# A change to a kernel

A Trainium2 kernel in raw Bass. Each change is traced through the code before it is run; then its result is given, and at the end why.

## The inputs

From the reference program:

~~~python
D_MODEL = 2048
BATCH = 1
SEQ = 512
DEPTH = 1
N_MIXERS = 4
D_FF = 4 * D_MODEL
EPS = 1e-6
NEG = -1e30
FORCE = 1e30
CONV_WIDTH = 31
NSA_HEADS = 16
NSA_HEAD_DIM = D_MODEL // NSA_HEADS
NSA_KV_GROUPS = 4
NSA_HPG = NSA_HEADS // NSA_KV_GROUPS
CMP_BLOCK = 32
CMP_STRIDE = 16
SEL_BLOCK = 64
SEL_TOPK = 16
WINDOW = 512
NSA_Q_CHUNK = 32
POOL_WINDOWS = (2, 4, 8, 16)
POOL_GROUPS = len(POOL_WINDOWS)
POOL_GROUP_DIM = D_MODEL // POOL_GROUPS
MLA_HEADS = 16
MLA_NOPE_DIM = 128
MLA_ROPE_DIM = 64
MLA_V_DIM = 128
MLA_Q_RANK = 512
MLA_KV_RANK = 256
ROPE_THETA = 10000.0
MLA_Q_CHUNK = 128
N_USES = tuple((DEPTH - m + N_MIXERS - 1) // N_MIXERS for m in range(N_MIXERS))
kernel_name = "hybrid_conv_nsa_pool_mla_trunk"
~~~

The reference program's inputs, by name, type and shape:

~~~text
x: float32 [1, 512, 2048]
c: float32 [1, 2048]
ada_w: float32 [1, 2048, 12288]
ada_b: float32 [1, 12288]
norm1_g: float32 [1, 2048]
norm2_g: float32 [1, 2048]
mlp_w1: float32 [1, 2048, 8192]
mlp_w2: float32 [1, 8192, 2048]
final_g: float32 [2048]
conv_w_in: float32 [1, 2048, 4096]
conv_b_in: float32 [1, 4096]
conv_w_dw: float32 [1, 31, 2048]
conv_b_dw: float32 [1, 2048]
conv_ln_g: float32 [1, 2048]
conv_ln_b: float32 [1, 2048]
conv_w_out: float32 [1, 2048, 2048]
conv_b_out: float32 [1, 2048]
nsa_w_q: float32 [0, 2048, 2048]
nsa_w_kv_cmp: float32 [0, 2048, 1024]
nsa_w_kv_slc: float32 [0, 2048, 1024]
nsa_w_kv_win: float32 [0, 2048, 1024]
nsa_cmp_pe: float32 [0, 2, 32, 128]
nsa_cmp_w1: float32 [0, 2, 32, 128, 128]
nsa_cmp_w2: float32 [0, 2, 128, 128]
nsa_w_gate: float32 [0, 2048, 48]
nsa_b_gate: float32 [0, 48]
nsa_w_o: float32 [0, 2048, 2048]
pool_w: float32 [0, 4, 512, 512]
pool_b: float32 [0, 2048]
pool_scale: float32 [0, 2048]
mla_w_dq: float32 [0, 2048, 512]
mla_q_norm_g: float32 [0, 512]
mla_w_uq: float32 [0, 512, 3072]
mla_w_dkv: float32 [0, 2048, 320]
mla_kv_norm_g: float32 [0, 256]
mla_w_uk: float32 [0, 256, 2048]
mla_w_uv: float32 [0, 256, 2048]
mla_w_o: float32 [0, 2048, 2048]
~~~

## The kernel

This version passes the check below. Parts that the changes do not touch are left out, as marked.

~~~python
from contextlib import ExitStack
import numpy as np
import concourse.bass as bass
from concourse import mybir
F32 = mybir.dt.float32
F32R = mybir.dt.float32r
ALU = mybir.AluOpType
ACT = mybir.ActivationFunctionType
ET = mybir.EngineType
P = 128
D = 2048
T = 512
KC = D // P
FF = 4 * D
# ... lines 15 to 23 stand in the diff
RAW = 4
WS = 2
ADA0 = 32
ADA0_SLOTS = 4
ROW = 2 * T
A0, A1, B0, B1, C0, W2_0 = 0, 8, 32, 40, 48, 56
NUNITS = C0 + 2 * BLK * NBLK
# ... lines 31 to 45 stand in the diff
          ("ln_g", KC), ("ln_b", KC), ("b_out", KC), ("w_dw", KC * TAPS)]
COL, _n = {}, 0
for _name, _w in PARAMS:
# ... lines 49 to 51 left out
def trunk_kernel(nc, xT, c, w, ada, par, out):
    x_d = xT.rearrange("(k p) t -> p k t", p=P)
    out_d = out.rearrange("(k p) t -> p k t", p=P)
    with ExitStack() as ctx:
        def sb(name, shape, dt=F32, scope=ctx):
            wide = int(np.prod(shape[1:])) % T == 0
            return scope.enter_context(nc.sbuf_tensor(name, shape, dt, align_bytes=ROW if wide else 32))
        def sem(name):
            return ctx.enter_context(nc.semaphore(name))
        pr = sb("pr", [P, NPAR])
        mod = sb("mod", [P, ADA])
        modb = sb("modb", [P, ADA])
        b1p = sb("b1p", [P, 2 * KC])
        g1b = sb("g1b", [P, KC])
        st = sb("st", [P, 16])
# ... lines 67 to 74 stand in the diff
        raw = sb("raw", [P, RAW, U])
        whi = sb("whi", [P, WS, U], F32R)
        wlo = sb("wlo", [P, WS, U], F32R)
        rstd = sb("rstd", [P, T])
        quad = sb("quad", [P, 4 * T])
        ta, tb, sq, ssum = (quad[:, i * T:(i + 1) * T] for i in range(4))
        with ExitStack() as early:
            csb = sb("csb", [P, D], scope=early)
            adar = sb("adar", [P, 2, D], scope=early)
            sig = sb("sig", [P, T], scope=early)
            pacc = sb("pacc", [P, T], scope=early)
            s1 = sb("s1", [P, T], scope=early)
            s2 = sb("s2", [P, T], scope=early)
        dhi = sb("dhi", [P, BLK * T], F32R)
# ... lines 89 to 97 stand in the diff
            return ap.bitcast(F32)
        def ch(buf, k, lo=0, n=T):
            return buf[:, bass.ds(k * T + lo, n)]
        def col(name, k, n=1):
            return pr[:, bass.ds(COL[name] + k, n)]
        x_in = [sem(f"x_in{i}") for i in range(4)]
        xr_in = [sem(f"xr_in{i}") for i in range(4)]
        c_in, par_in = sem("c_in"), sem("par_in")
        raw_in = [sem(f"raw_in{i}") for i in range(RAW)]
        w0_in = [sem(f"w0_in{i}") for i in range(2)]
# ... lines 108 to 114 stand in the diff
        cs_ready = sem("cs_ready")
        whi_done = sem("whi_done")
# ... lines 117 to 123 stand in the diff
        row_done = sem("row_done")
        row_copied = sem("row_copied")
        scaled_done = sem("scaled_done")
# ... lines 127 to 134 left out
        dv = sem("dv")
        ac = sem("ac")
        hf_ready = sem("hf_ready")
# ... lines 138 to 144 stand in the diff
        diag_done = sem("diag_done")
        pe_taps_done = sem("pe_taps_done")
        ln_used = sem("ln_used")
        mean_in = sem("mean_in")
        mean_done = sem("mean_done")
        glu_done = sem("glu_done")
        conv_done = sem("conv_done")
# ... lines 152 to 169 left out
        def loop(eng, n0, n1):
            return nc.Fori(n0, n1, engines=(eng,))
# ... lines 172 to 175 left out
        def raw_slot(q):
            return raw[:, q % 2 if by_two(q) else q % RAW, :]
        def wait_raw(eng, q, off=0):
            if q < A1:
                eng.wait_ge(w0_in[q % 2], 16 * (q // 2 + 1))
            elif by_two(q):
                eng.wait_ge(w1_in[q % 2], 16 * ((q - B0 - 2) // 2 + 1))
# ... lines 183 to 213 stand in the diff
                sp.dma_start(raw[:, q % 2:q % 2 + 1, :], w[:, q:q + 1, :]).then_inc(w0_in[q % 2], 16)
# ... lines 215 to 222 stand in the diff
            sp.dma_start(csb[:], c.partition_broadcast(P)).then_inc(c_in, 16)
            load_ada0(0)
            load_x(0)
# ... lines 226 to 229 left out
            sp.dma_start(pr[:], par).then_inc(par_in, 16)
# ... lines 231 to 240 left out
            load_ada0(ADA0 - 2)
            load_ada0(ADA0 - 1)
            for q in (A1, A1 + 1):
                sp.wait_ge(wlo_done, q - 1)
# ... lines 245 to 254 stand in the diff
                             x_d[:, 4 * g:4 * g + 4, :]).then_inc(xr_in[g], 16)
            def load_unit_b(q):
# ... lines 257 to 280 stand in the diff
                if 1 <= j <= 4:
                    x_again(j - 1)
                for _ in range(ADA_B0[j]):
                    load_ada_b(a)
# ... lines 285 to 334 left out
        def _(pe):
# ... lines 336 to 373 left out
            def inner_unit(slot, bank, q, off=0):
# ... lines 375 to 379 left out
                for k in range(KC):
                    last = low(bank, slot, k, ch(hhi, k), k == KC - 1)
                last.then_inc(unit_done, 1)
            def token_sums(bank, col0, src, start):
                for j in range(T // P):
                    last = pe.matmul(ps[:, bank, col0 + j:col0 + j + 1], src[:, j * P:(j + 1) * P], ones[:],
                                     start=start and j == 0, stop=False, skip_group_check=True)
                return last
            def keep_busy(n, bank, seen):
                pe.wait_ge(whi_done, seen)
                for _ in range(n):
                    pe.matmul(ps[:, bank, :], whi[:, 0, 0:P], whi[:, 0, 0:T], start=True, stop=True,
                              skip_group_check=True)
            def spread(bank, col0):
                for j in range(T // P):
                    last = pe.matmul(ps[:, bank, j * P:(j + 1) * P], st[:, col0 + j:col0 + j + 1].to_broadcast([P, P]),
# ... lines 396 to 398 left out
            for k in range(KC):
                pe.wait_ge(xsq_done, k + 1)
                last = pe.matmul(ps[0:1, 6, :], ones[:], x_squares[k % 2][:], start=k == 0, stop=k == KC - 1,
                                 skip_group_check=True)
                last.then_inc(xsq_used, 1)
            pe.wait_ge(row_copied, 1)
            for j in range(T // P):
                last = pe.matmul(ps[:, 5, j:j + 1], ta[0:1, j * P:(j + 1) * P], ones[0:1, :], start=j == 0,
# ... lines 407 to 414 left out
            for s in range(2):
                pe.wait_ge(glu_done, s + 1)
                inner_unit(0, 2 * s, A1 + 2 * s)
                inner_unit(1, 2 * s + 1, A1 + 2 * s + 1)
            with loop(ET.PE, 1, 6) as i:
                for s in range(2):
# ... lines 421 to 440 stand in the diff
                pe.wait_ge(csq_done, c + 1)
                token_sums(2, 0, sig if c % 2 else sq, False).then_inc(ln_used, 1)
            pe.wait_ge(mean_done, 1)
# ... lines 444 to 461 left out
            def w2_unit(m, q, off=0, wait_hidden=None, split=False):
                pe.wait_ge(whi_done, off + (q + 1))
                for nn in range(2):
# ... lines 465 to 474 left out
                    for k in range(BLK):
                        last = low(bank, m % 2, 8 * nn + k, ch(dhi, k), k == BLK - 1)
# ... lines 477 to 519 left out
        def _(act):
            def split_hi(q, off=0):
                wait_raw(act, q, off)
                if q >= WS:
                    act.wait_ge(unit_done, q - WS + 1 + off)
                act.activation(whi[:, q % WS, :], raw_slot(q), ACT.Copy).then_inc(whi_done, 1)
# ... lines 526 to 537 left out
            def h_hi(k, n, src):
                act.wait_ge(hf_ready, n + 1)
                act.activation(ch(hhi, k), src[:], ACT.Copy).then_inc(hhi_done, 1)
# ... lines 541 to 553 left out
            def h_first(k):
# ... lines 555 to 558 left out
                act.activation(h32[k % 2][:], scaled0[k % 2][:], ACT.Identity, scale=modb[:, 2 * k:2 * k + 1],
                               bias=modb[:, 2 * k + 1:2 * k + 2]).then_inc(hf_ready, 1)
                h_hi(k, k, h32[k % 2])
            h_first(0)
            for k in range(1, KC):
                if k % 2:
                    split_hi((k + 1) // 2)
                h_first(k)
            act.wait_ge(par_in, 16)
            def sigmoid(c, bank, n):
# ... lines 569 to 651 stand in the diff
                    act.wait_ge(hf_ready, KC + k + 1)
                    if k >= 2:
                        act.wait_ge(hlo_done, KC + k - 1)
                    act.activation(silus[k % 2][:], normed[k % 2][:], ACT.Silu, scale=col("ln_g", k),
                                   bias=col("ln_b", k)).then_inc(ac, 1)
                if k:
                    act.wait_ge(ac, k)
                    act.activation(ch(hhi, k - 1), silus[(k - 1) % 2][:], ACT.Copy).then_inc(hhi_done, 1)
# ... lines 660 to 666 left out
            def gated(n, bank):
                if n:
                    act.wait_ge(x1_done, n)
                act.activation(sig[:], ps[:, bank, :], ACT.Identity, scale=modb[:, M_G1 + n:M_G1 + n + 1],
                               bias=g1b[:, n:n + 1]).then_inc(yg_done, 1)
# ... lines 672 to 687 left out
            for j in range(8):
# ... lines 689 to 692 left out
                act.wait_ge(unit_done, B1 + j + 1)
                gated(n, j % 2)
                if j < 7:
                    split_hi(B1 + j + 2)
# ... lines 697 to 709 stand in the diff
                act.activation(relus[j % 2][:], ps[:, bank, :], ACT.Relu).then_inc(relu_done, 1)
                act.wait_ge(relu_done, n + 1)
                act.activation(squares[j % 2][:], relus[j % 2][:], ACT.Square).then_inc(dsq_done, 1)
            def hidden_hi(j, off=0):
                act.wait_ge(dsq_done, j + 1 + off)
                act.activation(ch(dhi, j % BLK), squares[j % 2][:], ACT.Copy).then_inc(dhi_done, 1)
# ... lines 716 to 750 left out
            for m in range(BLK):
# ... lines 752 to 755 left out
                for n in (2 * m, 2 * m + 1):
# ... lines 757 to 759 left out
                    act.activation((ta if n % 2 else sq)[:], ch(xb, n), ACT.Square).then_inc(x2sq_done, 1)
                    act.wait_ge(x2sq_done, n + 1)
                    act.activation(ch(xb, n), ch(xb, n), ACT.Copy, scale=col("final_g", n)).then_inc(fg_done, 1)
# ... lines 763 to 769 stand in the diff
                dve.wait_ge(dv, steps[0])
            dve.memset(ones[:], 1.0).then_inc(ones_set, 1)
            dve.wait_ge(par_in, 16)
            dve.tensor_scalar(b1p[:, 0:KC], pr[:, COL["ada_b"]:COL["ada_b"] + 2 * KC:2], 1.0, None, ALU.add
                              ).then_inc(small, 1)
            dve.tensor_scalar(b1p[:, KC:2 * KC], col("ada_b", M_SC2, KC), 1.0, None, ALU.add).then_inc(small, 1)
# ... lines 776 to 778 left out
            def ada_reduce(a):
                wait_ada(dve, a)
                s = ada_slot(a)
                cs = csb if a < G2_LATE else quad
                dve.scalar_tensor_tensor(s, s, 1.0, cs[:], ALU.mult, ALU.mult,
                                         accum_out=mod[:, a:a + 1]).then_inc(ada_used, 1)
            def lo_part(k, n, src):
                dve.wait_ge(hhi_done, n + 1)
                dve.tensor_tensor(ch(hlo, k), src[:], f(ch(hhi, k)), ALU.subtract).then_inc(hlo_done, 1)
# ... lines 788 to 791 left out
            def split_lo(q, off=0):
                dve.wait_ge(whi_done, q + 1 + off)
                dve.tensor_tensor(wlo[:, q % WS, :], raw_slot(q), f(whi[:, q % WS, :]), ALU.subtract
                                  ).then_inc(wlo_done, 1)
            def add_squares(n, done, seen, src=sq):
                dve.wait_ge(seen, n + 1)
                if n == 0:
                    dve.tensor_copy(ssum[:], src[:]).then_inc(done, 1)
                else:
                    dve.wait_ge(done, n)
                    dve.tensor_tensor(ssum[:], ssum[:], src[:], ALU.add).then_inc(done, 1)
            dve.wait_ge(cs_ready, 1)
# ... lines 804 to 810 stand in the diff
            dve.wait_ge(rstd_done, 1)
            scale_x(0)
            for k in range(KC):
                if k < KC - 2:
                    ada_reduce(2 * k + 4)
                if k < KC - 1:
                    scale_x(k + 1)
                if k < KC - 2:
                    ada_reduce(2 * k + 5)
                lo_part(k, k, h32[k % 2])
# ... lines 821 to 895 stand in the diff
                        dve.wait_ge(hf_ready, KC + k - 1)
                    dve.tensor_tensor(scaled[k % 2][:], ch(xb, k), mu[:], ALU.subtract).then_inc(dv, 1)
                    steps[0] += 1
                if k >= 2:
                    lo_part(k - 2, KC + k - 2, silus[k % 2])
                if k < KC:
                    dve.wait_ge(dv, steps[0])
# ... lines 903 to 908 left out
                dve.tensor_tensor(modb[:, M_G1:M_G1 + KC], mod[:, M_G1:M_G1 + KC], col("ada_b", M_G1, KC), ALU.add
                                  ).then_inc(small, 1)
# ... lines 911 to 917 left out
            for j in range(8):
                if j:
                    split_lo(B0 + 1 + j)
                    for k in range(4 * j + 2, min(4 * j + 6, KC + 2)):
                        z(k)
                for _ in range(ADA_B0[j]):
                    ada_reduce(a)
# ... lines 925 to 931 stand in the diff
                dve.tensor_tensor(ch(xb, n), sig[:], ch(xb, n), ALU.add).then_inc(x1_done, 1)
            for n in range(8):
                x1(n)
                if n == 6:
                    split_lo(B1 + 1)
# ... lines 937 to 939 left out
            for j in range(8):
                for _ in range(ADA_B1[j]):
# ... lines 942 to 956 stand in the diff
                add_squares(7 + j, ss1_done, x1sq_done)
            add_squares(15, ss1_done, x1sq_done)
            dve.wait_ge(small, SMALL_G1 + 3)
# ... lines 960 to 1001 stand in the diff
                dve.tensor_tensor(ch(dlo, j % BLK), squares[j % 2][:], f(ch(dhi, j % BLK)), ALU.subtract).then_inc(dlo_done, 1)
            def x2_half(n):
                dve.scalar_tensor_tensor(ch(xb, n), ps[:, 4 + n % 4, :], modb[:, M_G2 + n:M_G2 + n + 1], ch(xb, n),
                                         ALU.mult, ALU.add).then_inc(x2_done, 1)
# ... lines 1006 to 1019 left out
            def hidden_block(b):
                for j in range(BLK):
                    hidden_lo(BLK + j, 8 * b)
                    split_lo(W2_0 + BLK + j + 2, 16 * b)
            dve.wait_ge(cs_ready, 2)
            for m in range(BLK):
# ... lines 1026 to 1033 stand in the diff
                    ada_reduce(a)
                    ada_reduce(a + 1)
                    a += 2
                    gate2(a - 2, a).then_inc(small, 1)
            assert a == ADA
            hidden_block(0)
            with loop(ET.DVE, 1, NBLK - 1) as b:
                for m in range(BLK):
                    dve.wait_ge(unit_done, 16 * b + (W2_0 + m + 1))
# ... lines 1043 to 1064 left out
            for n in range(FIN_POOL):
                dve.tensor_tensor(ch(xb, n), ch(xb, n), ps[:, 1, :], ALU.mult).then_inc(fin_dve, 1)
        @block.gpsimd
        def _(pool):
            def split_lo(q, off=0):
                pool.wait_ge(whi_done, q + 1 + off)
# ... lines 1071 to 1077 stand in the diff
                pool.wait_ge(s2_done, c + 1)
                pool.tensor_tensor(s2[:], s2[:], sq[:], ALU.add).then_inc(s2_done, 1)
            pool.memset(ident[:], 0.0).then_inc(ident_clear, 1)
            pool.wait_ge(ident_clear, 1)
            pool.affine_select(out=ident[:], in_=ident[:], compare_op=ALU.not_equal, fill=1.0, base=0,
                               pattern=[[-1, P]], channel_multiplier=1).then_inc(ident_set, 1)
            pool.memset(s1[:], 0.0).then_inc(s1_done, 1)
            pool.memset(s2[:], 0.0).then_inc(s2_done, 1)
            pool.wait_ge(small, 2)
            for k in range(KC):
                pool.wait_ge(ada_used, 2 * k + 2)
                pool.tensor_tensor(modb[:, 2 * k:2 * k + 1], mod[:, 2 * k:2 * k + 1], b1p[:, k:k + 1], ALU.add
                                   ).then_inc(mod_sum, 1)
                pool.tensor_tensor(modb[:, 2 * k + 1:2 * k + 2], mod[:, 2 * k + 1:2 * k + 2],
                                   col("ada_b", 2 * k + 1), ALU.add).then_inc(small, 1)
                pool.wait_ge(mod_sum, k + 1)
                pool.tensor_tensor(modb[:, 2 * k:2 * k + 1], modb[:, 2 * k:2 * k + 1], col("norm1_g", k), ALU.mult
# ... lines 1095 to 1141 stand in the diff
                pool.tensor_tensor(ch(xb, n), ch(xb, n), rstd[:], ALU.mult).then_inc(fin_pool, 1)
def _tiles(m, rows, cols):
    t = m.reshape(m.shape[0] // P, P, m.shape[1] // P, P)[rows][:, :, cols]
    return t.transpose(1, 0, 2, 3).reshape(P, -1)
def _units(w_in, w_out, w1, w2):
    every = list(range(KC))
# ... lines 1148 to 1166 left out
def kernel(x, c, ada_w, ada_b, norm1_g, norm2_g, mlp_w1, mlp_w2, final_g, conv_w_in, conv_b_in, conv_w_dw,
# ... lines 1168 to 1176 left out
    ada = np.ascontiguousarray(np.asarray(ada_w)[0].T.reshape(ADA, P, D)[order])
# ... lines 1178 to 1195 left out
~~~

## The check

Each version is built for the chip and then run in the instruction-level simulator with its race detector on. The run must end, and the outputs must be finite and agree with the reference within bounds. A version can fail by a data race, a semaphore race, a deadlock, NaN or inf, wrong values, a read of memory that it has not written, or a refusal by the build. The simulator fills memory that was never written with NaN and refuses most reads of bytes that still belong to an earlier tile.

## Change 1, to the kernel above

~~~diff
--- before.py
+++ after.py
@@ -15,9 +15,10 @@
 BLK = 8
 NBLK = FF // P // BLK
 TAPS = 31
-SIDE = (28, 27, 26, 25)
-CHAIN = 26
-PE_TAPS = 12
+BEGIN = (29, 28)
+SIDE = (30, 27, 26, 25, 24, 23)
+SIDE_LAST = 5
+PE_TAPS = 10
 EPS = 1e-6
 TILES = 16
 U = TILES * P
@@ -31,15 +32,20 @@
 LO_POOL = B0 + 2
 M_G1, M_SC2, M_SH2, M_G2 = 2 * KC, 3 * KC, 4 * KC, 5 * KC
 ADA = 6 * KC
-ADA_A1 = 12
-ADA_B0, ADA_B1, ADA_C0 = (0, 0, 1, 1, 2, 3, 3, 3), (0, 2, 3, 3, 3, 3, 2, 0), (3, 3, 0, 2, 2, 0, 0, 0)
-ADA_B = 2 * KC + ADA_A1
-ADA_C = ADA_B + 1 + sum(ADA_B0) + sum(ADA_B1)
+ADA_LN = 3
+ADA_B0, ADA_B1, ADA_C0 = (0, 0, 1, 1, 3, 3, 3, 3), (0, 2, 3, 3, 3, 3, 3, 2), (2, 2, 2, 2, 2, 2, 1, 1)
+ADA_B = 2 * KC
+ADA_C = ADA_B + ADA_LN + sum(ADA_B0) + sum(ADA_B1)
 G2_LATE = ADA_C + sum(ADA_C0)
 SH2_EARLY = ADA_C - M_SH2
 STREAM2 = W2_0 + BLK
 HIDDEN_ORDER = (4, 5, 0, 1, 2, 3, 6, 7)
 LATE = 14
+HALVES = 24
+SIDE_AT = {0: 1, 2: 2, 3: 3, 5: 4, 6: 5, 8: 6, 9: 7, 11: 8, 12: 9, 14: 10, 15: 11, 17: 12, 19: 13, 21: 14}
+SQUARE_AT = {1: 0, 4: 1, 5: 2, 7: 3, 8: 4, 10: 5, 11: 6, 13: 7, 14: 8, 16: 9, 17: 10, 19: 11, 20: 12, 22: 13}
+GLU_AT = {1: (4, 6), 2: (5, 14), 3: (6, 22), 5: (7, 3), 6: (8, 10), 7: (9, 16), 8: (10, 22), 10: (11, 8),
+          11: (12, 15), 12: (13, 20)}
 FIN_POOL = 11
 SMALL_G1 = 2 * KC + 4
 PARAMS = [("ada_b", ADA), ("norm1_g", KC), ("norm2_g", KC), ("final_g", KC), ("b_in", 2 * KC), ("b_dw", KC),
@@ -67,8 +73,6 @@
         ones = sb("ones", [P, 1])
         ident = sb("ident", [P, P])
         dump = sb("dump", [P, 1])
-        with ExitStack() as between:
-            diags = sb("diags", [P, 2 * PE_TAPS * P], scope=between)
         hhi = sb("hhi", [P, KC * T], F32R)
         xb = sb("xb", [P, KC * T])
         hlo = sb("hlo", [P, KC * T], F32R)
@@ -89,9 +93,13 @@
         dlo = sb("dlo", [P, BLK * T], F32R)
         ps = ctx.enter_context(nc.psum_tensor("ps", [P, 8, T], F32))
         mu = ssum
+        diags = adar[:, 1, 0:PE_TAPS * P]
+        side_sum = (pacc[:], tb)
+        products = (ta, ssum, rstd[:], adar[:, 0, 0:T], adar[:, 0, T:2 * T])
         scaled0, h32 = (ta, ssum), (tb, sq)
         x_squares = (sig, pacc)
         scaled, normed, silus = (ta, s1), (tb, s2), (sq, pacc)
+        normed2 = (ta, s1, tb, s2)
         relus, squares = (ta, tb), (sq, ssum)
         first_squares = (ta, tb, sq, ssum)
         def f(ap):
@@ -108,7 +116,6 @@
         w1_in = [sem(f"w1_in{i}") for i in range(2)]
         adab_in = [sem(f"adab_in{i}") for i in range(ADA0_SLOTS)]
         g2_in = [sem(f"g2_in{i}") for i in range(2)]
-        ada_in = [sem(f"ada_in{i}") for i in range(2)]
         ada0_in = [sem(f"ada0_in{i}") for i in range(ADA0_SLOTS)]
         out_done = sem("out_done")
         ones_set, ident_clear, ident_set = sem("ones_set"), sem("ident_clear"), sem("ident_set")
@@ -117,7 +124,6 @@
         wlo_done = sem("wlo_done")
         unit_done = sem("unit_done")
         bank_done = sem("bank_done")
-        ada_mul = sem("ada_mul")
         ada_used = sem("ada_used")
         small = sem("small")
         mod_sum = sem("mod_sum")
@@ -138,7 +144,7 @@
         hhi_done = sem("hhi_done")
         hlo_done = sem("hlo_done")
         sig_done = sem("sig_done")
-        tb_clear = sem("tb_clear")
+        acc_clear = sem("acc_clear")
         side_mul = sem("side_mul")
         side_add = sem("side_add")
         acc_set = sem("acc_set")
@@ -183,31 +189,26 @@
             else:
                 n = (q - A1) // RAW if q < B0 + 2 else (q - STREAM2) // RAW + (7 if q % RAW < 2 else 6)
                 eng.wait_ge(raw_in[q % RAW], 16 * (n + 1) + (16 // RAW) * off)
+        def home(a):
+            return a % 4 if a < ADA_B else (a + 2) % 4 if a < G2_LATE else 2 + a % 2
         def ada_slot(a):
-            if a >= G2_LATE:
-                return raw[:, 2 + a % 2, :]
-            if 2 * KC <= a < ADA_B:
-                return adar[:, a % 2, :]
-            return adar[:, a % 4, :] if a % 4 < 2 else raw[:, a % 4, :]
-        def wait_ada(eng, a, off=0):
-            if a < 2 * KC:
-                eng.wait_ge(ada0_in[a % 4], 16 * (a // 4 + 1))
-            elif a < ADA_B:
-                eng.wait_ge(ada_in[a % 2], 16 * ((a - ADA0) // 2 + 1) + 8 * off)
+            return adar[:, home(a), :] if home(a) < 2 else raw[:, home(a), :]
+        def wait_ada(eng, a):
+            if a < ADA_B:
+                eng.wait_ge(ada0_in[home(a)], 16 * (a // 4 + 1))
             elif a < G2_LATE:
-                eng.wait_ge(adab_in[a % 4], 16 * ((a - ADA_B) // 4 + 1))
+                eng.wait_ge(adab_in[home(a)], 16 * ((a - ADA_B) // 4 + 1))
             else:
                 eng.wait_ge(g2_in[a % 2], 16 * ((a - G2_LATE) // 2 + 1))
+        def adds_until(c):
+            return (len(SIDE) - 1) * c
+        SIDE_ADDS = adds_until(KC - 1) + SIDE_LAST - 1
         @block.sync
         def _(sp):
             def load_unit(q, off=0):
                 sp.wait_ge(wlo_done, q - RAW + 1 + off)
                 sp.dma_start(raw[:, q % RAW:q % RAW + 1, :], w[:, bass.ds(q + off, 1), :]
                              ).then_inc(raw_in[q % RAW], 16)
-            def load_ada(a, off=0):
-                sp.wait_ge(ada_used, a - 1 + off)
-                sp.dma_start(adar[:, a % 2:a % 2 + 1, :], ada[:, bass.ds(a + off, 1), :]
-                             ).then_inc(ada_in[a % 2], 16)
             def load_unit0(q):
                 if q >= 2:
                     sp.wait_ge(wlo_done, q - 1)
@@ -215,8 +216,8 @@
             def load_ada0(a):
                 if a >= ADA0_SLOTS:
                     sp.wait_ge(ada_used, a - ADA0_SLOTS + 1)
-                home = adar if a % 4 < 2 else raw
-                sp.dma_start(home[:, a % 4:a % 4 + 1, :], ada[:, a:a + 1, :]).then_inc(ada0_in[a % 4], 16)
+                buf, n = adar if home(a) < 2 else raw, home(a)
+                sp.dma_start(buf[:, n:n + 1, :], ada[:, a:a + 1, :]).then_inc(ada0_in[n], 16)
             def load_x(i):
                 sp.dma_start(xb[:, 4 * i * T:4 * (i + 1) * T].rearrange("p (k t) -> p k t", t=T),
                              x_d[:, 4 * i:4 * i + 4, :]).then_inc(x_in[i], 16)
@@ -245,10 +246,8 @@
                 sp.dma_start(raw[:, q % RAW:q % RAW + 1, :], w[:, q:q + 1, :]).then_inc(raw_in[q % RAW], 16)
             sp.wait_ge(ada_used, ADA0)
             with loop(ET.SP, 0, 6) as i:
-                for s in range(2):
-                    load_unit(A1 + 2 + 2 * s, 4 * i)
-                    load_unit(A1 + 3 + 2 * s, 4 * i)
-                    load_ada(2 * KC + s, 2 * i)
+                for q in range(RAW):
+                    load_unit(A1 + 2 + q, 4 * i)
             def x_again(g):
                 sp.wait_ge(hf_ready, KC + 4 * g + 4)
                 sp.dma_start(xb[:, 4 * g * T:4 * (g + 1) * T].rearrange("p (k t) -> p k t", t=T),
@@ -257,24 +256,27 @@
                 sp.wait_ge(wlo_done, q - 1)
                 sp.dma_start(raw[:, q % 2:q % 2 + 1, :], w[:, q:q + 1, :]).then_inc(w1_in[q % 2], 16)
             def load_ada_b(a):
-                if a % 4 >= 2 and a < ADA_B + 4:
-                    sp.wait_ge(wlo_done, B0 - 3 + a % 4)
+                if a < ADA_B + 2:
+                    sp.wait_ge(wlo_done, B0 - 1 + a - ADA_B)
+                elif a == ADA_B + 2:
+                    sp.wait_ge(side_add, SIDE_ADDS)
+                elif a == ADA_B + 3:
+                    sp.wait_ge(pe_taps_done, 1)
                 else:
-                    sp.wait_ge(ada_used, a - 1 if a < ADA_B + 2 else a - 3)
-                home = adar if a % 4 < 2 else raw
-                sp.dma_start(home[:, a % 4:a % 4 + 1, :], ada[:, a:a + 1, :]).then_inc(adab_in[a % 4], 16)
+                    sp.wait_ge(ada_used, a - 3)
+                buf, n = adar if home(a) < 2 else raw, home(a)
+                sp.dma_start(buf[:, n:n + 1, :], ada[:, a:a + 1, :]).then_inc(adab_in[n], 16)
             def load_g2(a):
                 sp.wait_ge(ada_used, a - 1)
                 sp.dma_start(raw[:, 2 + a % 2:3 + a % 2, :], ada[:, a:a + 1, :]).then_inc(g2_in[a % 2], 16)
-            assert ADA_B % 4 == 0 and G2_LATE % 4 == 0
-            load_ada_b(ADA_B + 2)
+            assert ADA_B % 4 == 0 and G2_LATE % 2 == 0
             load_ada_b(ADA_B)
-            load_ada_b(ADA_B + 3)
+            load_ada_b(ADA_B + 1)
             load_unit_b(B0 + 2)
             load_unit_b(B0 + 3)
-            load_ada_b(ADA_B + 1)
-            load_ada_b(ADA_B + 4)
-            a = ADA_B + 5
+            for a in range(ADA_B + 2, ADA_B + ADA_LN + 4):
+                load_ada_b(a)
+            a = ADA_B + ADA_LN + 4
             for j in range(8):
                 if j:
                     load_unit_b(B0 + 3 + j)
@@ -421,20 +423,19 @@
                     pe.wait_ge(glu_done, 2 * i + (3 + s))
                     inner_unit(0, 2 * s, A1 + 2 * s, 4 * i)
                     inner_unit(1, 2 * s + 1, A1 + 2 * s + 1, 4 * i)
-            for n, c in enumerate((KC - 2, KC - 1)):
-                pe.wait_ge(glu_done, c + 1)
-                for j in range(PE_TAPS - 1, -1, -1):
-                    back, d = TAPS - 1 - j, n * PE_TAPS + j
-                    pe.wait_ge(diag_done, n * PE_TAPS + PE_TAPS - j)
-                    last = pe.matmul(ps[:, 1 + 2 * n, back:T], diags[:, d * P:(d + 1) * P], ch(xb, c, 0, T - back),
-                                     start=j == PE_TAPS - 1, stop=False, skip_group_check=True)
-                last.then_inc(pe_taps_done, 1)
             pe.wait_ge(s1_done, LATE + 1)
             token_sums(0, 0, s1, True)
             pe.wait_ge(s2_done, LATE + 1)
+            pe.wait_ge(glu_done, KC)
             token_sums(2, 0, s2, True)
+            pe.wait_ge(diag_done, PE_TAPS)
+            for j in range(PE_TAPS - 1, -1, -1):
+                back = TAPS - 1 - j
+                last = pe.matmul(ps[:, 3, back:T], diags[:, j * P:(j + 1) * P], ch(xb, KC - 1, 0, T - back),
+                                 start=j == PE_TAPS - 1, stop=False, skip_group_check=True)
+            last.then_inc(pe_taps_done, 1)
             for c in range(LATE, KC):
-                pe.wait_ge(conv_done, c + 2)
+                pe.wait_ge(conv_done, c + 1)
                 last = token_sums(0, 0, ch(xb, c), False)
                 if c == KC - 1:
                     last.then_inc(mean_in, 1)
@@ -569,83 +570,67 @@
                 act.wait_ge(glu_done, n)
                 act.activation(sig[:], ps[:, bank, :], ACT.Sigmoid, bias=col("b_in", c + KC)).then_inc(sig_done, 1)
             def c_square(c):
-                act.wait_ge(conv_done, c + 2)
-                late = isinstance(c, int) and c > LATE
+                act.wait_ge(conv_done, c + 1)
+                late = c > LATE
                 if not late:
                     act.wait_ge(s2_done, c + 1)
                 act.activation((sig if late and c % 2 else sq)[:], ch(xb, c), ACT.Square).then_inc(csq_done, 1)
+            def tap(out, c, j, **kw):
+                back = TAPS - 1 - j
+                return act.activation(out[:, back:T], ch(xb, c, 0, T - back), scale=col("w_dw", c * TAPS + j), **kw)
+            def begin_sums(c):
+                act.wait_ge(glu_done, max(c + 1, 4))
+                if c >= 2:
+                    act.wait_ge(conv_done, c - 1)
+                for n, j in enumerate(BEGIN):
+                    tap(ps[:, 4 + 2 * n + c % 2, :], c, j, func=ACT.Copy).then_inc(acc_set, 1)
             def side_products(c):
                 act.wait_ge(glu_done, c + 1)
-                if not (isinstance(c, int) and c == 0):
-                    act.wait_ge(acc_set, 2 * c)
-                for out, j in zip((pacc, ta, ssum, rstd), SIDE):
-                    last = act.activation(out[:, TAPS - 1 - j:T], ch(xb, c, 0, T - (TAPS - 1 - j)), ACT.Copy,
-                                          scale=col("w_dw", c * TAPS + j))
-                last.then_inc(side_mul, 1)
-            def begin_sums(c, s):
-                if not isinstance(c, int) or c >= 2:
-                    act.wait_ge(conv_done, c)
-                act.activation(ps[:, 4 + s, :], ch(xb, c), ACT.Identity, scale=col("w_dw", c * TAPS + 30),
-                               bias=col("b_dw", c)).then_inc(acc_set, 1)
-                act.wait_ge(side_add, 3 * c + 3)
-                act.activation(ps[:, 6 + s, :], pacc[:], ACT.Copy).then_inc(acc_set, 1)
+                if c >= 2:
+                    act.wait_ge(conv_done, c - 1)
+                if c:
+                    act.wait_ge(side_add, adds_until(c))
+                tap(side_sum[c % 2], c, SIDE[0], func=ACT.Identity, bias=col("b_dw", c)).then_inc(side_mul, 1)
+                for out, j in zip(products, SIDE[1:SIDE_LAST if c == KC - 1 else None]):
+                    tap(out, c, j, func=ACT.Copy).then_inc(side_mul, 1)
+            def diagonals(j0, j1):
+                for j in range(j0, j1):
+                    act.activation(diags[:, j * P:(j + 1) * P], ident[:], ACT.Copy,
+                                   scale=col("w_dw", (KC - 1) * TAPS + j)).then_inc(diag_done, 1)
             for c in range(3):
                 act.wait_ge(bank_done, 2 * c + 2)
                 sigmoid(c, 2 * c + 1, c)
+            act.wait_ge(unit_done, A1)
+            sigmoid(3, 7, 3)
+            begin_sums(0)
+            split_hi(9)
+            act.wait_ge(ada_used, ADA0)
             side_products(0)
-            act.wait_ge(unit_done, A1)
-            split_hi(9)
-            sigmoid(3, 7, 3)
-            act.wait_ge(glu_done, 4)
-            begin_sums(0, 0)
-            side_products(1)
-            begin_sums(1, 1)
-            def ada_sum(a, off):
-                act.wait_ge(ada_mul, a - 2 * KC + 1 + off)
-                act.activation(adar[:, a % 2, :], adar[:, a % 2, :], ACT.Copy,
-                               accum_out=mod[:, bass.ds(a + off, 1)]).then_inc(ada_used, 1)
-            def a1_chunk(i, s):
-                first = isinstance(i, int) and i == 0 and s == 0
-                split_hi(A1 + 2 + 2 * s, 4 * i)
-                if not first:
-                    ada_sum(2 * KC + s - 1, 2 * i)
-                    c_square(2 * i + (s - 1))
-                split_hi(A1 + 3 + 2 * s, 4 * i)
-                sigmoid(2 * i + (4 + s), 2 * s + 1, 2 * i + (4 + s))
-                side_products(2 * i + (2 + s))
-                begin_sums(2 * i + (2 + s), s)
-            def diagonals(n):
-                for j in range(PE_TAPS - 1, -1, -1):
-                    d = n * PE_TAPS + j
-                    act.activation(diags[:, d * P:(d + 1) * P], ident[:], ACT.Copy,
-                                   scale=col("w_dw", (KC - 2 + n) * TAPS + j)).then_inc(diag_done, 1)
-            a1_chunk(0, 0)
-            a1_chunk(0, 1)
-            with loop(ET.Activation, 1, 4) as i:
-                a1_chunk(i, 0)
-                a1_chunk(i, 1)
-            for c in range(12, KC):
-                q = A1 + 2 * (c - 4)
-                split_hi(q + 2)
-                ada_sum(2 * KC + c - 5, 0)
-                c_square(c - 5)
-                if c == 12 or c == KC - 1:
-                    n = 10 if c == 12 else 14
-                    side_products(n)
-                    begin_sums(n, 0)
-                split_hi(q + 3)
-                sigmoid(c, 2 * (c % 2) + 1, c)
-                if c < KC - 1:
-                    side_products(c - 1)
-                    begin_sums(c - 1, (c - 1) % 2)
+            begin_sums(1)
             act.wait_ge(ident_set, 1)
-            diagonals(0)
+            for i in range(HALVES):
+                q, c = A1 + i, 4 + i // 2
+                if i % 2:
+                    act.wait_ge(unit_done, q + 1)
+                    sigmoid(c, 2 * (c % 2) + 1, c)
+                if i < HALVES - 1:
+                    split_hi(q + 2)
+                if i in SIDE_AT:
+                    if SIDE_AT[i] >= 2:
+                        begin_sums(SIDE_AT[i])
+                    side_products(SIDE_AT[i])
+                if i in SQUARE_AT:
+                    c_square(SQUARE_AT[i])
+                if i == 18:
+                    diagonals(0, 5)
+                if i == 20:
+                    diagonals(5, PE_TAPS)
+            begin_sums(KC - 1)
             side_products(KC - 1)
-            diagonals(1)
+            c_square(KC - 2)
+            split_hi(B0 + 1)
             preload(ACT.Sqrt)
-            begin_sums(KC - 1, 1)
-            for c in range(11, KC):
-                c_square(c)
+            c_square(KC - 1)
             root(2, 2, 0)
             def z(k):
                 if k < KC:
@@ -697,13 +682,20 @@
             x1_square(15)
             split_hi(C0 + 1)
             root(3, 3)
-            for k in range(6):
-                h_hi(k, 2 * KC + k, normed[k % 2])
+            def h2_hi(k):
+                if k >= 4:
+                    act.wait_ge(small, SMALL_G1 + 3 + (k - SH2_EARLY) // 2 + 1)
+                act.wait_ge(hf_ready, 2 * KC + k + 1)
+                act.activation(ch(hhi, k), normed2[k % 4][:], ACT.Identity, bias=modb[:, M_SH2 + k:M_SH2 + k + 1]
+                               ).then_inc(hhi_done, 1)
+            act.wait_ge(small, SMALL_G1 + 3)
+            for k in range(4):
+                h2_hi(k)
             for j in range(7):
                 split_hi(C0 + 2 + j)
-                for k in range(4 * j + 6, 4 * j + 10):
+                for k in (2 * j + 4, 2 * j + 5):
                     if k < KC:
-                        h_hi(k, 2 * KC + k, normed[k % 2])
+                        h2_hi(k)
             def hidden(j, bank, off=0):
                 n = j + off
                 act.wait_ge(dlo_done, n - 1)
@@ -763,7 +755,7 @@
             root(4, 1)
         @block.vector
         def _(dve):
-            steps = [0]
+            steps, n_shift = [0], [0]
             def chain(ins):
                 steps[0] += 1
                 ins.then_inc(dv, 1)
@@ -804,7 +796,6 @@
             for a in range(3):
                 ada_reduce(a)
             dve.wait_ge(stat_done, 1)
-            dve.memset(pacc[:, 0:2], 0.0).then_inc(conv_done, 1)
             variance(5)
             ada_reduce(3)
             split_lo(0)
@@ -821,75 +812,64 @@
                 if k % 2:
                     split_lo((k + 1) // 2)
             dve.wait_ge(hlo_done, KC)
-            dve.memset(tb[:, 0:1], 0.0).then_inc(tb_clear, 1)
             n_small = 2 + 2 * KC
             def glu(c, bank):
                 dve.wait_ge(sig_done, c + 1)
                 dve.scalar_tensor_tensor(ch(xb, c), ps[:, bank, :], col("b_in", c), sig[:], ALU.add, ALU.mult
                                          ).then_inc(glu_done, 1)
-            def conv(c, s, n0):
-                acc = ps[:, 4 + s, :], ps[:, 6 + s, :]
-                shared = isinstance(c, int) and c >= KC - 2
-                taps = list(range(24, PE_TAPS - 1 if shared else -1, -1)) + [29]
+            def conv(c):
+                acc, part = (ps[:, 4 + c % 2, :], ps[:, 6 + c % 2, :]), side_sum[c % 2]
+                shared = c == KC - 1
+                taps = range(TAPS - 1 - len(BEGIN) - (SIDE_LAST if shared else len(SIDE)), PE_TAPS - 1 if shared else -1, -1)
+                glu_c, glu_n = GLU_AT[c] if c in GLU_AT else (None, None)
                 for n, j in enumerate(taps):
                     back = TAPS - 1 - j
                     if n < 2:
-                        dve.wait_ge(acc_set, 2 * c + 2)
+                        dve.wait_ge(acc_set, 2 * c + n + 1)
                     else:
-                        dve.wait_ge(dv, n0 + (n - 1))
-                    out = acc[n % 2]
-                    if j == 29:
-                        assert n % 2 == 1
-                        dve.wait_ge(conv_done, c + 1)
-                        out = tb
-                    dve.scalar_tensor_tensor(out[:, back:T], ch(xb, c, 0, T - back), col("w_dw", c * TAPS + j),
-                                             acc[n % 2][:, back:T], ALU.mult, ALU.add).then_inc(dv, 1)
-                dve.wait_ge(dv, n0 + len(taps))
+                        dve.wait_ge(dv, steps[0] - 1)
+                    out = acc[n % 2][:, back:T]
+                    dve.scalar_tensor_tensor(out, ch(xb, c, 0, T - back), col("w_dw", c * TAPS + j), out,
+                                             ALU.mult, ALU.add).then_inc(dv, 1)
+                    steps[0] += 1
+                    if n == glu_n:
+                        glu(glu_c, 2 * (glu_c % 2))
+                dve.wait_ge(dv, steps[0])
+                dve.wait_ge(side_add, adds_until(c) + (SIDE_LAST if shared else len(SIDE)) - 1)
+                chain(dve.tensor_tensor(part, acc[1], part, ALU.add))
                 if not shared:
-                    dve.tensor_tensor(ch(xb, c), acc[0], tb[:], ALU.add).then_inc(conv_done, 1)
+                    dve.tensor_tensor(ch(xb, c), acc[0], part, ALU.add).then_inc(conv_done, 1)
                     return
                 back = TAPS - PE_TAPS
-                dve.wait_ge(pe_taps_done, c - KC + 3)
-                dve.tensor_tensor(ch(xb, c), acc[0], tb[:], ALU.add).then_inc(dv, 1)
-                dve.wait_ge(dv, n0 + len(taps) + 1)
-                dve.tensor_tensor(ch(xb, c, back, T - back), ch(xb, c, back, T - back),
-                                  ps[:, 1 + 2 * (c - KC + 2), back:T], ALU.add).then_inc(conv_done, 1)
-                steps[0] += len(taps) + 1
+                dve.wait_ge(pe_taps_done, 1)
+                chain(dve.tensor_tensor(ch(xb, c), acc[0], part, ALU.add))
+                dve.tensor_tensor(ch(xb, c, back, T - back), ch(xb, c, back, T - back), ps[:, 3, back:T], ALU.add
+                                  ).then_inc(conv_done, 1)
             for c in range(4):
                 glu(c, 2 * c)
-            dve.wait_ge(tb_clear, 1)
-            for c in range(3):
-                conv(c, c % 2, steps[0])
-                steps[0] += CHAIN
-                if c < 2:
-                    glu(4 + c, 2 * c)
-            with loop(ET.DVE, 0, 3) as i:
+            dve.wait_ge(glu_done, 4)
+            for n in range(len(BEGIN)):
                 for s in range(2):
-                    conv(2 * i + (3 + s), 1 - s, 2 * CHAIN * i + (steps[0] + CHAIN * s))
-                    glu(2 * i + (6 + s), 2 * s)
-            steps[0] += 6 * CHAIN
-            conv(9, 1, steps[0])
-            steps[0] += CHAIN
-            with loop(ET.DVE, 0, 2) as i:
-                for s in range(2):
-                    conv(2 * i + (10 + s), s, 2 * CHAIN * i + (steps[0] + CHAIN * s))
-                    glu(2 * i + (12 + s), 2 * s)
-            steps[0] += 4 * CHAIN
-            for c in (KC - 2, KC - 1):
-                conv(c, c % 2, steps[0])
-            a = 2 * KC + ADA_A1 - 1
+                    dve.memset(ps[:, 4 + 2 * n + s, 0:n + 1], 0.0).then_inc(acc_clear, 1)
+            dve.wait_ge(acc_clear, 4)
+            for c in range(KC):
+                if c >= 14:
+                    glu(c, 2 * (c % 2))
+                conv(c)
+            a = ADA_B
             dve.wait_ge(ada_used, a)
             ada_reduce(a)
             dve.wait_ge(mean_in, 1)
             dve.tensor_scalar(st[:, 12:16], ps[:, 0, 0:4], 1.0 / D, None, ALU.mult).then_inc(mean_done, 1)
             ada_reduce(a + 1)
-            a += 2
             dve.wait_ge(mean_done, 1)
             chain(dve.tensor_tensor(st[:, 0:4], st[:, 12:16], st[:, 12:16], ALU.mult))
             dve.wait_ge(ln_used, KC - LATE)
             chain(dve.scalar_tensor_tensor(st[:, 0:4], ps[:, 2, 0:4], 1.0 / D, st[:, 0:4], ALU.mult, ALU.subtract))
             chain(dve.tensor_scalar(st[:, 0:4], st[:, 0:4], 0.0, EPS, ALU.max, ALU.add))
             dve.reciprocal(st[:, 4:8], st[:, 0:4]).then_inc(var_done, 1)
+            ada_reduce(a + 2)
+            a += ADA_LN
             def z(k):
                 if k < KC:
                     if k >= 2:
@@ -925,7 +905,7 @@
                     a += 1
                     if a == M_SC2:
                         gate1()
-            assert a == ADA_B + 1 + sum(ADA_B0)
+            assert M_SC2 <= a == ADA_B + ADA_LN + sum(ADA_B0)
             def x1(n):
                 dve.wait_ge(yg_done, n + 1)
                 dve.wait_ge(xr_in[n // 4], 16)
@@ -942,15 +922,18 @@
                     ada_reduce(a)
                     a += 1
                 if j == 6:
+                    assert a >= M_SH2
+                    dve.wait_ge(ada_used, M_SH2)
+                    dve.scalar_tensor_tensor(modb[:, M_SC2:M_SC2 + KC], mod[:, M_SC2:M_SC2 + KC], 1.0,
+                                             b1p[:, KC:2 * KC], ALU.mult, ALU.add).then_inc(small, 1)
+                    dve.wait_ge(small, SMALL_G1 + 1)
+                    dve.tensor_tensor(modb[:, M_SC2:M_SC2 + KC], modb[:, M_SC2:M_SC2 + KC],
+                                      col("norm2_g", 0, KC), ALU.mult).then_inc(small, 1)
+                if j == 7:
                     assert a == ADA_C
                     dve.wait_ge(ada_used, a)
-                    dve.scalar_tensor_tensor(modb[:, M_SC2:M_SC2 + KC], mod[:, M_SC2:M_SC2 + KC], 1.0,
-                                             b1p[:, KC:2 * KC], ALU.mult, ALU.add).then_inc(small, 1)
                     dve.tensor_tensor(modb[:, M_SH2:a], mod[:, M_SH2:a], col("ada_b", M_SH2, SH2_EARLY), ALU.add
                                       ).then_inc(small, 1)
-                    dve.wait_ge(small, SMALL_G1 + 2)
-                    dve.tensor_tensor(modb[:, M_SC2:M_SC2 + KC], modb[:, M_SC2:M_SC2 + KC],
-                                      col("norm2_g", 0, KC), ALU.mult).then_inc(small, 1)
                 x1(8 + j)
                 if j < 7:
                     split_lo(B1 + j + 2)
@@ -960,42 +943,45 @@
             dve.wait_ge(stat_done, 2)
             variance(2)
             def h2(k):
-                if k < KC:
-                    if k >= 2:
-                        dve.wait_ge(hf_ready, 2 * KC + k - 1)
-                    dve.tensor_tensor(scaled[k % 2][:], ch(xb, k), rstd[:], ALU.mult).then_inc(dv, 1)
-                    steps[0] += 1
-                if k >= 2:
-                    lo_part(k - 2, 2 * KC + k - 2, normed[k % 2])
-                if k < KC:
-                    dve.wait_ge(dv, steps[0])
-                    if k >= 2:
-                        dve.wait_ge(hlo_done, 2 * KC + k - 1)
-                    dve.tensor_scalar(normed[k % 2][:], scaled[k % 2][:], modb[:, M_SC2 + k:M_SC2 + k + 1],
-                                      modb[:, M_SH2 + k:M_SH2 + k + 1], ALU.mult, ALU.add).then_inc(hf_ready, 1)
+                if k >= 4:
+                    dve.wait_ge(hlo_done, 2 * KC + k - 3)
+                dve.scalar_tensor_tensor(normed2[k % 4][:], ch(xb, k), modb[:, M_SC2 + k:M_SC2 + k + 1], rstd[:],
+                                         ALU.mult, ALU.mult).then_inc(hf_ready, 1)
+            def h2_lo(k):
+                dve.wait_ge(hhi_done, 2 * KC + k + 1)
+                dve.scalar_tensor_tensor(ch(hlo, k), normed2[k % 4][:], modb[:, M_SH2 + k:M_SH2 + k + 1],
+                                         f(ch(hhi, k)), ALU.add, ALU.subtract).then_inc(hlo_done, 1)
             split_lo(C0 + 1)
             dve.wait_ge(rstd_done, 4)
-            for k in range(6):
+            for k in range(4):
                 h2(k)
+                if k:
+                    h2_lo(k - 1)
+            h2_lo(3)
             for j in range(8):
                 if j:
                     split_lo(C0 + 1 + j)
-                    for k in range(4 * j + 2, min(4 * j + 6, KC + 2)):
-                        h2(k)
+                    if j < 7:
+                        h2(2 * j + 2)
+                        h2(2 * j + 3)
+                        h2_lo(2 * j + 2)
+                        h2_lo(2 * j + 3)
+                a0 = a
                 for _ in range(ADA_C0[j]):
                     ada_reduce(a)
                     a += 1
-                    if a == M_G2:
-                        assert j == 1
-                        late = slice(ADA_C, M_G2)
-                        dve.wait_ge(ada_used, M_G2)
-                        dve.tensor_tensor(modb[:, late], mod[:, late], col("ada_b", ADA_C, M_G2 - ADA_C), ALU.add
-                                          ).then_inc(small, 1)
-                        dve.wait_ge(small, SMALL_G1 + 4)
+                if a0 < M_G2:
+                    dve.wait_ge(ada_used, a)
+                    assert a <= M_G2
+                    dve.tensor_tensor(modb[:, a0:a], mod[:, a0:a], col("ada_b", a0, a - a0), ALU.add
+                                      ).then_inc(small, 1)
+                    n_shift[0] += 1
             assert a == G2_LATE
             def gate2(a0, a1):
                 dve.wait_ge(ada_used, a1)
                 return dve.tensor_tensor(modb[:, a0:a1], mod[:, a0:a1], col("ada_b", a0, a1 - a0), ALU.add)
+            n_small = SMALL_G1 + 3 + n_shift[0]
+            dve.wait_ge(small, n_small)
             gate2(M_G2, G2_LATE).then_inc(x2_done, 1)
             def hidden_lo(j, off=0):
                 dve.wait_ge(dhi_done, j + 1 + off)
@@ -1026,8 +1012,8 @@
                 dve.wait_ge(unit_done, W2_0 + m + 1)
                 if m == 0:
                     dve.wait_ge(x2_done, 1)
-                if m >= 2:
-                    dve.wait_ge(small, SMALL_G1 + 3 + m)
+                if m >= 1:
+                    dve.wait_ge(small, n_small + m)
                 x2(m)
                 split_lo(W2_0 + m + 2)
                 if a < ADA:
@@ -1071,7 +1057,7 @@
                 pool.tensor_tensor(wlo[:, q % WS, :], raw[:, q % RAW, :], f(whi[:, q % WS, :]), ALU.subtract
                                    ).then_inc(wlo_done, 1)
             def c_sums(c):
-                pool.wait_ge(conv_done, c + 2)
+                pool.wait_ge(conv_done, c + 1)
                 pool.wait_ge(s1_done, c + 1)
                 pool.tensor_tensor(s1[:], s1[:], ch(xb, c), ALU.add).then_inc(s1_done, 1)
                 pool.wait_ge(csq_done, c + 1)
@@ -1095,47 +1081,24 @@
                                    ).then_inc(small, 1)
             pool.wait_ge(wlo_done, A1 + 1)
             split_lo(A1 + 1)
-            pool.wait_ge(ada_used, 2 * KC)
-            pool.wait_ge(cs_ready, 1)
             def side_sums(c):
-                pool.wait_ge(side_mul, c + 1)
-                for n, (src, j) in enumerate(zip((ta, ssum, rstd), SIDE[1:])):
-                    part = slice(TAPS - 1 - j, T)
+                part, n0 = side_sum[c % 2], adds_until(c)
+                for n, j in enumerate(SIDE[1:SIDE_LAST if c == KC - 1 else None]):
+                    cols = slice(TAPS - 1 - j, T)
+                    pool.wait_ge(side_mul, len(SIDE) * c + n + 2)
                     if n:
-                        pool.wait_ge(side_add, 3 * c + n)
-                    pool.tensor_tensor(pacc[:, part], pacc[:, part], src[:, part], ALU.add).then_inc(side_add, 1)
-            def ada_product(a, off=0):
-                wait_ada(pool, a, off)
-                pool.tensor_tensor(adar[:, a % 2, :], adar[:, a % 2, :], csb[:], ALU.mult).then_inc(ada_mul, 1)
-            def a1_chunk(i, s):
-                split_lo(A1 + 2 + 2 * s, 4 * i)
-                if not (isinstance(i, int) and i == 0 and s == 0):
-                    c_sums(2 * i + (s - 1))
-                split_lo(A1 + 3 + 2 * s, 4 * i)
-                side_sums(2 * i + (2 + s))
-                ada_product(2 * KC + s, 2 * i)
+                        pool.wait_ge(side_add, n0 + n)
+                    pool.tensor_tensor(part[:, cols], part[:, cols], products[n][:, cols], ALU.add
+                                       ).then_inc(side_add, 1)
             side_sums(0)
-            side_sums(1)
-            a1_chunk(0, 0)
-            a1_chunk(0, 1)
-            with loop(ET.Pool, 1, 4) as i:
-                a1_chunk(i, 0)
-                a1_chunk(i, 1)
-            for c in range(12, KC):
-                q = A1 + 2 * (c - 4)
-                split_lo(q + 2)
-                c_sums(c - 5)
-                if c == 12:
-                    side_sums(10)
-                if c == KC - 1:
-                    side_sums(14)
-                split_lo(q + 3)
-                side_sums(c - 1 if c < KC - 1 else c)
-                if c < KC - 1:
-                    ada_product(2 * KC + c - 4)
-            c_sums(11)
-            c_sums(12)
-            c_sums(13)
+            for i in range(HALVES - 1):
+                split_lo(A1 + i + 2)
+                if i in SIDE_AT:
+                    side_sums(SIDE_AT[i])
+                if i in SQUARE_AT:
+                    c_sums(SQUARE_AT[i])
+            side_sums(KC - 1)
+            split_lo(B0 + 1)
             pool.wait_ge(fg_done, KC)
             pool.wait_ge(rstd_done, 5)
             for n in range(FIN_POOL, KC):
~~~

### Trace

1. Hunks in order.
- Constants: `BEGIN` (29, 28), six `SIDE` taps, `PE_TAPS` 10, new ada schedule, `SIDE_AT`, `SQUARE_AT`, `GLU_AT`.
- `diags` moves into `adar[:, 1, 0:1280]`; `side_sum` = (`pacc`, `tb`); `products` use `ta`, `ssum`, `rstd`, `adar` slot 0; `normed2`.
- `ada_in`, `ada_mul`, `tb_clear` go; `acc_clear` comes.
- SP: `home(a)`, new waits in `load_ada_b`.
- PE: taps of chunk 15 into bank 3; `conv_done` waits drop by one.
- ACT: `tap`, `begin_sums` (banks 4 to 7), `side_products`, unrolled `HALVES` loop, `h2_hi`.
- DVE: new `conv`, PSUM memsets, `h2`, `h2_lo`, `small` counts.
- Pool: `side_sums`, unrolled loop, added `split_lo(B0 + 1)`.

2. Constants. ADA_B = 32, ADA_C = 32+3+14+19 = 68, G2_LATE = 82, SH2_EARLY = 4, SMALL_G1 = 36, SIDE_ADDS = 75+4 = 79. After the B0 loop a = 49 ≥ 48. At B1 j = 6, a = 66 ≥ 64; at j = 7, a = 68. In C0, a reaches 80 at j = 5, so n_shift = 6. All asserts hold.

3. Tap coverage. Ordinary chunk: DVE runs `range(22, -1, -1)`, 23 taps, n up to 22, and the largest `GLU_AT` n is 22. BEGIN and SIDE cover 23 to 30. Chunk 15: DVE runs 23..10, SIDE[0:5] gives 30, 27..24, PE gives 9..0. No tap is lost or doubled. `GLU_AT` issues glu 4..13 in order, and 14, 15 follow from `if c >= 14`.

4. Memsets against `begin_sums`. DVE clears column 0 of banks 4, 5 and columns 0:2 of banks 6, 7 after `dve.wait_ge(glu_done, 4)`. ACT's `begin_sums(0)` waits only `glu_done >= max(c + 1, 4)` = 4, then writes `ps[:, 4, 1:T]` and `ps[:, 6, 2:T]`. No ACT line waits on `acc_clear`; its only wait is `dve.wait_ge(acc_clear, 4)`. Both engines are released by the same increment, from glu(3).
Are the bytes disjoint? Tap 29 has back 1 and writes from column 1; the memset covers 0:1. Tap 28 has back 2 against 0:2. The addresses do not overlap.
Does that make it safe? The Trainium skill, "PSUM — Partial Sum Buffer", states that two engines on one bank and quadrant collide even at disjoint columns, raising an error and mostly dropping the writes, and that PSUM is to be guarded by bank. Both accesses span all 128 partitions of banks 4 and 6. Nothing orders them: a bank conflict between ACT and DVE.
For banks 5 and 7, `begin_sums(1)` comes after `side_products(0)` but also waits only `glu_done >= 4`, so it is formally unordered with the memsets too. The removed code wrote these banks whole from ACT and had no DVE memset in PSUM, so the exposure is new.

5. Steady use of banks 4 to 7. `begin_sums(c)` waits `conv_done >= c - 1`, the end of conv(c-2), the last reader of that parity's banks. DVE waits `acc_set >= 2c+n+1` before touching each bank. The final reads include the leading columns, which hold the memset zeros throughout, since DVE taps have back ≥ 8. Closed by these waits.

6. Liveness of the ACT/DVE/PE cycle. conv(1) contains glu(4) at n = 6, needing sigmoid(4) at ACT i = 1. `begin_sums(1)` precedes the loop, so conv(1) starts. Its end needs side_add 10, from `side_products(1)` at i = 0, which waits `glu_done >= 2` and `side_add >= 5`; both are reachable.
At i = 2, `begin_sums(2)` waits `conv_done >= 1`, from conv(0), which holds no glu. At i = 3, sigmoid(5) waits `glu_done >= 5` (glu 4, conv(1)). At i = 5, sigmoid(6) needs glu 5 in conv(2), begun at i = 2.
At i = 7, sigmoid(7) needs glu 6 in conv(3), begun at i = 3. At i = 9, sigmoid(8) needs glu 7 in conv(5), begun at i = 6; conv(4) has its side work at i = 5.
Middle: `begin_sums(8)` at i = 11 waits `glu_done >= 9` (glu 8, conv(6), sigmoid(8) at i = 9) and `conv_done >= 7`; conv(6) got its side products at i = 8. `begin_sums(11)` at i = 15 needs glu 11, inside conv(10), begun at i = 14, with sigmoid(11) issued first at i = 15. Satisfied.
Last: `begin_sums(14)` at i = 21 needs `glu_done >= 15`; glu(14) follows conv(13), begun at i = 19, and sigmoid(14) is first at i = 21. glu(15) follows conv(14) and sigmoid(15) at i = 23. `c_square(13)` at i = 22 needs conv(13). No cycle appears.

7. `side_mul` and `side_add`. ACT increments six per chunk up to chunk 14, so Pool's `6c + n + 2` names product n. `side_products(c)` waits `side_add >= 5c` before reusing `products` and `conv_done >= c - 1` before `side_sum[c % 2]`. For chunk 15 the counts end at 75+4 = 79, equal to SIDE_ADDS. Products in `adar` slot 0 and `diags` in slot 1 follow `act.wait_ge(ada_used, ADA0)`.

8. `ch(xb, c)` overwrite at the end of conv(c). ACT's reads are covered through `acc_set` and `side_add`, PE's through `pe_taps_done`. Bank 3 taps follow `glu_done >= KC`, so glu(15) and sigmoid(15) are done with banks 2 and 3.

9. ada loads. home(32), home(33) = raw 2, 3; the waits `wlo_done >= 31, 32` name split_lo(30), split_lo(31), the last readers. home(34) = adar 0 waits side_add 79; home(35) = adar 1 waits `pe_taps_done`. Later loads wait `ada_used >= a - 3`, the reduce of a-4 in the same home. Load 38 needs reduce 34, issued at `ada_reduce(a + 2)`. Semaphore counts `16 * ((a - 32) // 4 + 1)` match per home.

10. `split_hi(B0 + 1)` and `split_lo(B0 + 1)`. The old loop ended at q+3 = 33; the new loop ends at 32 and adds 33 afterwards. Totals of `whi_done` and `wlo_done` are kept.

11. h2 path. `small`: 39 after the B1 loop, then +1 per C0 step up to j = 5. `h2_hi(k)` waits 39 + (k-4)//2 + 1: k = 4 needs 40 (columns 68:70, j = 0), k = 15 needs 45 (j = 5). DVE issues h2(4) at j = 1, after that shift. `normed2[k % 4]` reuse waits `hlo_done >= 32+k-3`, which follows `hhi_done`. Whether `s1` and `s2` are free for h2(1) and h2(3): the old `normed` and `scaled` held the same four buffers at this point, and DVE passes `stat_done >= 2` and `rstd_done >= 4` first. The PE waits on `hhi_done` in the C0 phase are left out.

12. `small` in the W2 loop: n_small = 45, wait 45+m. gate2 increments while a < 96: seven times, m = 0..6, so m = 7 waits 52, which is reached.

13. Space. `diags` left a closed scope and now lives inside `adar`; nothing grows.

14. Weighing. Counts, taps and waits close everywhere except step 4. There the DVE memsets of banks 4 and 6 and ACT's `begin_sums(0)` writes to the same banks are both released by `glu_done >= 4` with no order between them. The bytes are disjoint, so a pass stays possible if only addresses are compared. By the bank rule the forecast is a PSUM bank conflict at the start of the convolution.

Verdict before the run: it fails with a data race (chance of passing: 27 in 100).

### Result

The version failed with a data race.

~~~text
PsumBankConflict: PSUM bank conflict (core 0): Activation WRITE(ps) and the earlier DVE WRITE(ps) both use PSUM bank 4, partitions 0-31, and nothing orders them: the earlier instruction is DVE instruction #83 and engine Activation is only synchronized with DVE instructions through #82.
Prior Instruction I-4622 : DVE Memset wait:S[glu_done]>=4 out=[dt.float32@ps_set+2048:[[4096, 128], [1, 1]]] mode=Const constant=0  update:S[acc_clear]++1
Current Instruction I-3344 : ACT Activation wait:S[glu_done]>=4 out=[dt.float32@ps_set+2049:[[4096, 128], [1, 511]]] in=[dt.float32@xb_set:[[8192, 128], [1, 511]], 0, dt.float32@pr_set+269:[[736, 128], [1, 1]], 0] func=ActivationFunctionType.Copy  update:S[acc_set]++1
~~~

## Trying a fix

Step 4 found this fault. DVE instruction #83 is the memset of column 0 in bank 4; Activation writes columns 1 to 511 there and knows DVE only through #82, glu(3). A repair must hold `begin_sums(0)` until all four `acc_clear` increments arrive, which also covers bank 6 and, by program order, banks 5 and 7 of `begin_sums(1)`.

~~~diff
--- before.py
+++ after.py
@@ -603,4 +603,5 @@
             act.wait_ge(unit_done, A1)
             sigmoid(3, 7, 3)
+            act.wait_ge(acc_clear, 4)
             begin_sums(0)
             split_hi(9)
~~~

The four memsets are the only increments of `acc_clear`, so a count of 4 proves all of them complete before Activation writes banks 4 to 7. They depend on glu(3), whose sigmoid(3) is issued before the new wait, so no cycle arises. No later count moves. The remaining risk is a hidden fault, above all in the C0 phase, where ada reductions now run up to j = 7 and the Activation lines that follow are partly left out. Chance of passing: 73 in 100.

The patched version passed the check.

The pass confirms the missing order in step 4, in the simulator, and the patched version was not run on a chip. The patch cures the fault. It gives up one small overlap: `begin_sums(0)`, which fills banks 4 and 6, now also waits for the memsets of banks 5 and 7. The try's "must hold" was too strict for `begin_sums(0)`: the wait for the memset of bank 7, the last of the four, could stand before `begin_sums(1)` instead. The older `dve.wait_ge(acc_clear, 4)` has become redundant, since DVE's `acc_set` waits imply it. The C0 risk named in the forecast did not show.

## Why change 1 failed

The deciding rule is in the Trainium skill, "PSUM — Partial Sum Buffer": two engines on one bank and quadrant collide even at disjoint columns. The check applies the same rule. On a chip an overlap would raise the collision error and mostly drop colliding writes, so the harm is real. Before the change ACT alone filled these banks, whole, so there was no fill by a second engine to order.

The trace in hindsight. Step 4 decided it, by the right cause. One figure in step 5 is wrong: chunk 15 starts its DVE taps at 23, so their smallest back is 7, not 8. Its conclusion stands, since the memset columns end before column 2. The result settles the doubt in step 14: the checker compares banks and quadrants, not only addresses. The second exposure named in step 4, banks 5 and 7 against `begin_sums(1)`, was not reported; the patched version closes it by ACT's program order behind its one wait. Step 11 rested on left-out PE waits and on the old use of `s1` and `s2`. The patched version keeps those lines and passes, which supports them in the simulator only.

To carry over. When a change lets two engines access one PSUM bank in the same quadrant, such as a DVE memset of the leading columns and an ACT write of the rest, check that one access waits for the completion of the other, directly or through a chain of waits. A shared upstream wait and disjoint columns do not order them.
